# Retimed window schedule, prompt softmax normalisation moved from the vector engine to the scalar engine, one bulk copy of the sample convolution columns, regrouped token transposes

A Trainium2 kernel in raw Bass, reviewed for correctness before it was run.

## The reference

~~~python
import math
import jax, jax.numpy as jnp
from jax import lax
import numpy as np
D_MODEL = 2048
BATCH = 1
SEQ = 512
DEPTH = 2
DEC_BATCH = 8
DEC_SEQ = 4
PAST_LEN = 2048
PAGE_SIZE = 128
N_HEADS = 8
HEAD_DIM = 128
N_KV_HEADS = 2
ATT_W = N_HEADS * HEAD_DIM
KV_W = N_KV_HEADS * HEAD_DIM
N_IDX_HEADS = 16
IDX_DIM = 64
TOPK_MAX = 256
CONV_W = D_MODEL // 2
CONV_K = 31
ROPE_THETA = 500000.0
QBLOCK = 128
EPS = 1e-6
IN_WIDTHS = (ATT_W, KV_W, KV_W, N_IDX_HEADS * IDX_DIM, IDX_DIM, N_IDX_HEADS, ATT_W, 2 * CONV_W, CONV_W, 2 * D_MODEL)
N_IN = sum(IN_WIDTHS)
kernel_name = 'dsa_conformer_gated_hybrid_step'
F32 = jnp.float32
def rms_norm(x, g):
    xf = x.astype(F32)
    y = xf * lax.rsqrt(jnp.mean(xf * xf, axis=-1, keepdims=True) + EPS)
    return (y * g.astype(F32)).astype(x.dtype)
def layer_norm(x, g, b):
    xf = x.astype(F32)
    mu = jnp.mean(xf, axis=-1, keepdims=True)
    xc = xf - mu
    y = xc * lax.rsqrt(jnp.mean(xc * xc, axis=-1, keepdims=True) + EPS)
    return (y * g.astype(F32) + b.astype(F32)).astype(x.dtype)
def rope(x, pos):
    rd = x.shape[-1] // 4
    half = rd // 2
    inv = ROPE_THETA ** (-jnp.arange(half, dtype=F32) / half)
    ang = pos.astype(F32)[:, None] * inv[None, :]
    cos = jnp.cos(ang)[:, None, :]
    sin = jnp.sin(ang)[:, None, :]
    xf = x.astype(F32)
    x1 = xf[..., :half]
    x2 = xf[..., half:rd]
    out = jnp.concatenate([x1 * cos - x2 * sin, x2 * cos + x1 * sin, xf[..., rd:]], axis=-1)
    return out.astype(x.dtype)
def split_in(z):
    offs = []
    acc = 0
    for w in IN_WIDTHS[:-1]:
        acc += w
        offs.append(acc)
    return jnp.split(z, offs, axis=-1)
def dsa_attend(q, qi, wi, k, v, ki, q_pos, top_k):
    b, t = q.shape[:2]
    n_keys = k.shape[1]
    dots = jnp.einsum('bthd,bsd->bths', qi.astype(F32), ki.astype(F32)) * (IDX_DIM ** -0.5)
    score = jnp.einsum('bths,bth->bts', jax.nn.relu(dots), wi.astype(F32))
    visible = jnp.arange(n_keys, dtype=jnp.int32)[None, :] <= q_pos[:, None]
    score = jnp.where(visible[None], score, -jnp.inf)
    _, idx = lax.top_k(score, top_k)
    valid = idx <= q_pos[None, :, None]
    take = jax.vmap(lambda rows, ids: rows[ids])
    kg = take(k, idx).astype(F32)
    vg = take(v, idx).astype(F32)
    qg = q.astype(F32).reshape(b, t, N_KV_HEADS, N_HEADS // N_KV_HEADS, HEAD_DIM)
    s = jnp.einsum('btkgd,btnkd->btkgn', qg, kg) * (HEAD_DIM ** -0.5)
    s = jnp.where(valid[:, :, None, None, :], s, -jnp.inf)
    p = jax.nn.softmax(s, axis=-1)
    o = jnp.einsum('btkgn,btnkd->btkgd', p, vg)
    return o.reshape(b, t, ATT_W).astype(q.dtype)
def attend_blocked(q, qi, wi, k, v, ki, top_k):
    b, s = q.shape[:2]
    nb = s // QBLOCK
    def to_blocks(a):
        return jnp.moveaxis(a.reshape((b, nb, QBLOCK) + a.shape[2:]), 1, 0)
    starts = jnp.arange(nb, dtype=jnp.int32) * QBLOCK
    def one(args):
        qb, qib, wib, s0 = args
        pos = s0 + jnp.arange(QBLOCK, dtype=jnp.int32)
        return dsa_attend(qb, qib, wib, k, v, ki, pos, top_k)
    o = lax.map(one, (to_blocks(q), to_blocks(qi), to_blocks(wi), starts))
    return jnp.moveaxis(o, 0, 1).reshape(b, s, ATT_W)
def mixer_layer(x, c, q_pos, top_k, k_past, v_past, ki_past, conv_past,
                norm_g, w_ada, b_ada, w_in, q_norm_g, k_norm_g, idx_k_norm_g,
                conv_w, conv_b, conv_ln_g, conv_ln_b, w_attn_out, w_conv_out, w_out):
    b, t, _ = x.shape
    mod = jax.nn.silu(c) @ w_ada + b_ada
    shift, scale, gate = jnp.split(mod, 3, axis=-1)
    h = rms_norm(x, norm_g) * (1 + scale[:, None]) + shift[:, None]
    zq, zk, zv, zqi, zki, zwi, zga, zglu, zgc, zmerge = split_in(h @ w_in)
    q = rope(rms_norm(zq.reshape(b, t, N_HEADS, HEAD_DIM), q_norm_g), q_pos)
    k = rope(rms_norm(zk.reshape(b, t, N_KV_HEADS, HEAD_DIM), k_norm_g), q_pos)
    v = zv.reshape(b, t, N_KV_HEADS, HEAD_DIM)
    qi = rope(zqi.reshape(b, t, N_IDX_HEADS, IDX_DIM), q_pos)
    ki = rope(rms_norm(zki, idx_k_norm_g)[:, :, None], q_pos)[:, :, 0]
    wi = zwi * (N_IDX_HEADS ** -0.5)
    if k_past is None:
        attn = attend_blocked(q, qi, wi, k, v, ki, top_k)
    else:
        k_all = jnp.concatenate([k_past.astype(k.dtype), k], axis=1)
        v_all = jnp.concatenate([v_past.astype(v.dtype), v], axis=1)
        ki_all = jnp.concatenate([ki_past.astype(ki.dtype), ki], axis=1)
        attn = dsa_attend(q, qi, wi, k_all, v_all, ki_all, q_pos, top_k)
    y_att = (attn * jax.nn.silu(zga)) @ w_attn_out
    za, zb = jnp.split(zglu, 2, axis=-1)
    u = za * jax.nn.sigmoid(zb)
    if conv_past is None:
        conv_past = jnp.zeros((b, CONV_K - 1, CONV_W), u.dtype)
    conv_in = jnp.concatenate([conv_past.astype(u.dtype), u], axis=1)
    new_conv = conv_in[:, -(CONV_K - 1):]
    d = lax.conv_general_dilated(conv_in, conv_w[:, None, :].astype(u.dtype), window_strides=(1,),
                                 padding='VALID', dimension_numbers=('NWC', 'WIO', 'NWC'),
                                 feature_group_count=CONV_W) + conv_b
    d = layer_norm(d, conv_ln_g, conv_ln_b)
    y_conv = (jax.nn.silu(d) * jax.nn.silu(zgc)) @ w_conv_out
    g_att, g_conv = jnp.split(jax.nn.sigmoid(zmerge), 2, axis=-1)
    out = (g_att * y_att + g_conv * y_conv) @ w_out
    x = x + gate[:, None] * out
    return x, k, v, ki, new_conv
def setup_inputs(seed: int = 0) -> dict:
    key = jax.random.key(seed)
    ks = jax.random.split(key, 24)
    n_pages = PAST_LEN // PAGE_SIZE
    n_phys = (DEC_BATCH * n_pages * 5) // 4
    nrm = jax.random.normal
    page_table = jax.random.permutation(ks[8], n_phys)[:DEC_BATCH * n_pages].reshape(DEC_BATCH, n_pages).astype(jnp.int32)
    return {
        'x_prompt': nrm(ks[0], (BATCH, SEQ, D_MODEL), F32),
        'x_sample': nrm(ks[1], (DEC_BATCH, DEC_SEQ, D_MODEL), F32),
        'c_prompt': nrm(ks[2], (BATCH, D_MODEL), F32),
        'c_sample': nrm(ks[3], (DEC_BATCH, D_MODEL), F32),
        'cache_k': nrm(ks[4], (DEPTH, n_phys, PAGE_SIZE, N_KV_HEADS, HEAD_DIM), F32),
        'cache_v': nrm(ks[5], (DEPTH, n_phys, PAGE_SIZE, N_KV_HEADS, HEAD_DIM), F32),
        'cache_kidx': nrm(ks[6], (DEPTH, n_phys, PAGE_SIZE, IDX_DIM), F32),
        'state_conv': 0.5 * nrm(ks[7], (DEPTH, DEC_BATCH, CONV_K - 1, CONV_W), F32),
        'page_table': page_table,
        'norm_g': 1.0 + 0.02 * nrm(ks[9], (DEPTH, D_MODEL), F32),
        'w_ada': 0.5 * D_MODEL ** -0.5 * nrm(ks[10], (DEPTH, D_MODEL, 3 * D_MODEL), F32),
        'b_ada': 0.01 * nrm(ks[11], (DEPTH, 3 * D_MODEL), F32),
        'w_in': D_MODEL ** -0.5 * nrm(ks[12], (DEPTH, D_MODEL, N_IN), F32),
        'q_norm_g': 1.0 + 0.02 * nrm(ks[13], (DEPTH, HEAD_DIM), F32),
        'k_norm_g': 1.0 + 0.02 * nrm(ks[14], (DEPTH, HEAD_DIM), F32),
        'idx_k_norm_g': 1.0 + 0.02 * nrm(ks[15], (DEPTH, IDX_DIM), F32),
        'conv_w': CONV_K ** -0.5 * nrm(ks[16], (DEPTH, CONV_K, CONV_W), F32),
        'conv_b': 0.01 * nrm(ks[17], (DEPTH, CONV_W), F32),
        'conv_ln_g': 1.0 + 0.02 * nrm(ks[18], (DEPTH, CONV_W), F32),
        'conv_ln_b': 0.01 * nrm(ks[19], (DEPTH, CONV_W), F32),
        'w_attn_out': ATT_W ** -0.5 * nrm(ks[20], (DEPTH, ATT_W, D_MODEL), F32),
        'w_conv_out': CONV_W ** -0.5 * nrm(ks[21], (DEPTH, CONV_W, D_MODEL), F32),
        'w_out': D_MODEL ** -0.5 * nrm(ks[22], (DEPTH, D_MODEL, D_MODEL), F32),
    }
def reference(x_prompt, x_sample, c_prompt, c_sample, cache_k, cache_v, cache_kidx, state_conv, page_table,
              norm_g, w_ada, b_ada, w_in, q_norm_g, k_norm_g, idx_k_norm_g,
              conv_w, conv_b, conv_ln_g, conv_ln_b, w_attn_out, w_conv_out, w_out):
    seq = x_prompt.shape[1]
    dec_batch, dec_seq = x_sample.shape[:2]
    n_pages = page_table.shape[1]
    page = cache_k.shape[2]
    past_len = n_pages * page
    pos_p = jnp.arange(seq, dtype=jnp.int32)
    pos_s = past_len + jnp.arange(dec_seq, dtype=jnp.int32)
    topk_p = min(TOPK_MAX, seq // 4)
    topk_s = min(TOPK_MAX, (past_len + dec_seq) // 4)
    xp, xs = x_prompt, x_sample
    kps, vps, kips, cps, kss, vss, kiss, css = [], [], [], [], [], [], [], []
    for l in range(DEPTH):
        lp = (norm_g[l], w_ada[l], b_ada[l], w_in[l], q_norm_g[l], k_norm_g[l], idx_k_norm_g[l],
              conv_w[l], conv_b[l], conv_ln_g[l], conv_ln_b[l], w_attn_out[l], w_conv_out[l], w_out[l])
        xp, kp, vp, kip, cp = mixer_layer(xp, c_prompt, pos_p, topk_p, None, None, None, None, *lp)
        k_past = cache_k[l][page_table].reshape(dec_batch, past_len, N_KV_HEADS, HEAD_DIM)
        v_past = cache_v[l][page_table].reshape(dec_batch, past_len, N_KV_HEADS, HEAD_DIM)
        ki_past = cache_kidx[l][page_table].reshape(dec_batch, past_len, IDX_DIM)
        xs, ks_, vs_, kis_, cs_ = mixer_layer(xs, c_sample, pos_s, topk_s, k_past, v_past, ki_past, state_conv[l], *lp)
        kps.append(kp); vps.append(vp); kips.append(kip); cps.append(cp)
        kss.append(ks_); vss.append(vs_); kiss.append(kis_); css.append(cs_)
    return (xp, xs, jnp.stack(kps), jnp.stack(vps), jnp.stack(kips), jnp.stack(cps),
            jnp.stack(kss), jnp.stack(vss), jnp.stack(kiss), jnp.stack(css))
_drawn_inputs = setup_inputs
def setup_inputs(seed=0):
    import zlib
    import numpy as np
    out = dict(_drawn_inputs(seed))
    spreads = {}
    factors = {'cache_k': 4.664,
     'cache_v': 3.641,
     'cache_kidx': 3.973,
     'norm_g': 2.694,
     'b_ada': 3.951,
     'q_norm_g': 8.0,
     'k_norm_g': 2.905,
     'idx_k_norm_g': 2.765,
     'conv_b': 8.0,
     'conv_ln_g': 8.0,
     'conv_ln_b': 8.0}
    for name, (base, spread) in spreads.items():
        noise = np.random.default_rng([zlib.crc32(name.encode()), seed]).standard_normal(out[name].shape)
        drawn = base * np.exp(spread * noise) if base else spread * noise
        out[name] = __import__('jax').numpy.asarray(drawn.astype(out[name].dtype))
    for name, factor in factors.items():
        out[name] = (out[name] * factor).astype(out[name].dtype)
    return out
~~~

## The kernel before

This version passed the check below.

Parts that the change does not touch are left out, as marked.

~~~python
from contextlib import ExitStack
import concourse.bass as bass
from concourse import mybir
F32 = mybir.dt.float32
F32R = mybir.dt.float32r
I32 = mybir.dt.int32
ACT = mybir.ActivationFunctionType
ALU = mybir.AluOpType
AX_X = mybir.AxisListType.X
ds = bass.ds
P = 128
DEPTH, DM, SEQ, SEQS, STEPS = 2, 2048, 512, 8, 4
NS = SEQS * STEPS
TOK = SEQ + NS
HALF = TOK // 2
KT = DM // P
PAST, PAGE = 2048, 128
PAGES = PAST // PAGE
NKEY = PAST + STEPS
HEADS, HD, KVH, IH, ID = 8, 128, 2, 16, 64
GROUP = HEADS // KVH
ATT, KVW, CW_, TAPS = HEADS * HD, KVH * HD, DM // 2, 31
HIST = TAPS - 1
TOPK_P = min(256, SEQ // 4)
TOPK_S = min(256, NKEY // 4)
EPS = 1e-6
NEG = -3.0e38
BIG = 1.0e30
QT = SEQ // P
CT_ = CW_ // P
C_Q = 0
C_K = C_Q + ATT
C_V = C_K + KVW
C_QI = C_V + KVW
C_KI = C_QI + IH * ID
C_WI = C_KI + ID
C_GA = C_WI + IH
C_GLU = C_GA + ATT
C_GC = C_GLU + 2 * CW_
C_MG = C_GC + CW_
N_KI, N_QI, N_K, N_V, N_Q, N_GLU, N_MA, N_GC, N_MB, N_GA, N_MG, N_OUT, NG = 0, 1, 5, 6, 7, 11, 19, 27, 31, 39, 43, 51, 59
SETS = 67
CHUNKS = DEPTH * NG * 4
R_NORM, R_BADA, R_QG, R_KG, R_IG, R_CB, R_LG, R_LB, N_PAR = 0, 16, 64, 65, 66, 67, 75, 83, 91
T_ID, T_ONE, T_ONE64, T_SWQ, T_SWI, T_TRI, T_TRIB, T_EXP = (P * i for i in range(8))
T_UMS = T_EXP + P
T_COMB = T_UMS + STEPS
T_ROWS = T_COMB + 9
N_CON = 1072
T_CQ, T_SQ, T_CI, T_SI = (N_CON + i * TOK for i in range(4))
T_MASK = N_CON + 4 * TOK
N_TAB = T_MASK + 2 * SEQS * NS
H_TOK = 3
H_DOTS = 8
H_QI = 41
H_KX = 68
H_KTAIL = H_KX + 32
H_SUM = 112
H_TOPP = 125
H_LP = 142
H_AS = 198
A_STEP = 6
H_COMB = H_AS + A_STEP * 7 + 10
def tables():
    import numpy as np
    t = np.zeros((P, N_TAB), np.float32)
    t[:, T_ID:T_ID + P] = np.eye(P)
    t[:, T_ONE:T_ONE + P] = 1.0
    for a in range(2):
        t[64 * a:64 * a + 64, T_ONE64 + 64 * a:T_ONE64 + 64 * a + 64] = 1.0
    pos = np.concatenate([np.arange(SEQ), np.tile(PAST + np.arange(STEPS), SEQS)]).astype(np.float32)
    for dim, swap, cos, sin in ((HD, T_SWQ, T_CQ, T_SQ), (ID, T_SWI, T_CI, T_SI)):
        half = dim // 8
        inv = np.float32(500000.0) ** (-(np.arange(half, dtype=np.float32) / np.float32(half)))
        ang = (pos[:, None] * inv[None, :].astype(np.float32)).astype(np.float32)
        c, s = np.cos(ang).T, np.sin(ang).T
# ... lines 77 to 117 left out
W_LANDED = []
# ... lines 119 to 124 left out
ADA_FIRST = 64
ADA_ALL = 192
def ada_slot(d):
    return d % 7 if d < ADA_FIRST else 4 + (d - ADA_FIRST) % 3
def ada_landed_at(d):
    return 16 * sum(1 for x in range(d + 1) if ada_slot(x) == ada_slot(d))
def ada_range(n, i, half):
    p = 4 * (n - N_MG - 1) + i
    if p < 0:
        return range(0)
    a, b = ((ADA_FIRST + (3 * x if x <= 8 else 24 + 2 * (x - 8))) for x in (p, p + 1))
    mid = a + (b - a + 1) // 2
    return range(a, mid) if half == 0 else range(mid, b)
def taps_by(h):
    if h < H_DOTS:
        return 0
    if h < 40:
        return h - 7
    return min(CT_ * TAPS, 32 + 3 * (h - 39))
def halves_p(h):
    return max(0, min(3 * 16, 3 * (h - H_TOPP + 1)))
def halves_s(h):
    if h < H_LP:
        return 0
    if h < H_LP + 28:
        return h - H_LP + 1
    return min(64, 28 + (4 * (h - H_LP - 27) + 2) // 3)
H_BIAS = next(h for h in range(256) if halves_s(h) == 64)
P_UNITS = [(qt, g, hp) for qt in range(QT) for g in range(KVH) for hp in range(2)]
def p_start(w):
    return H_LP + (w if w < 8 else 8 + 2 * (w - 8))
def p_part(l, w, part):
    return l * 24 + (w if w < 8 else 8 + 2 * (w - 8) + part)
def turn_at(b, j):
    return H_AS + A_STEP * b + (0, 1, 3, 4)[j]
def logits_at(b):
    return H_AS + A_STEP * b + 5
def ptail_at(b):
    return logits_at(b) + 1
def pturn_at(b):
    return logits_at(b) + 2
def values_at(b):
    return logits_at(b) + 3
TT = [(0, P), (P, P), (2 * P, P), (3 * P, P), (SEQ, NS)]
QOFF = [0, P, 3 * P, 6 * P]
NPR = 10 * P
def trunk_kernel(nc, x_prompt, x_sample, c_prompt, c_sample, cache_k, cache_v, cache_kidx, state_conv, page_table,
# ... lines 172 to 175 left out
    with ExitStack() as ctx:
        x_spill = nc.dram_tensor("x_spill", [P, KT, TOK], F32).ap()
        gate_spill = nc.dram_tensor("gate_spill", [P, 2 * KT, TOK], F32).ap()
        yc_spill = nc.dram_tensor("yc_spill", [P, CT_, TOK], F32).ap()
        bias_spill = nc.dram_tensor("bias_spill", [NS, NKEY], F32).ap()
        def at(word, name, shape, dt=F32):
            assert word % 8 == 0
            with ExitStack() as area:
                if word:
                    area.enter_context(nc.sbuf_tensor(f"gap_{name}", [P, word], F32))
                return area.enter_context(nc.sbuf_tensor(name, shape, dt))
# ... lines 187 to 204 left out
        C = 28904
# ... lines 206 to 284 left out
        acc = ctx.enter_context(nc.psum_tensor("acc", [P, 4, 512], F32))
        aux = ctx.enter_context(nc.psum_tensor("aux", [P, 4, 512], F32))
# ... lines 287 to 290 left out
        def samp(ap):
            return ap.rearrange("p (b t) -> p b t", t=STEPS)
        def accv(m):
            return acc[:, 2 * m:2 * m + 2, 0:HALF]
        def ada_place(d):
            return raw[:, ada_slot(d)] if ada_slot(d) < 4 else ada_ring[:, ada_slot(d) - 4]
        names = """w_landed0 w_landed1 w_landed2 w_landed3 w_hi w_lo w_used m0_done acc0_free acc1_free
            tables_in params_in rows_in cs_in x_turned x_copied c_turned c_zeroed c_ready params_turned params_ready eps_set
            sq_ready ssq_added ssq_ps rstd_x hs_ready hs_hi h_lo h_mid h_hi x_first x_kept0 x_kept1
            ada_landed0 ada_landed1 ada_landed2 ada_landed3 ada_landed4 ada_landed5 ada_landed6 ada_used ada_rowed mod_turned mod_done
            aux_ready swap_used std_ready rope_done tok_turned tok_done tok_stored
            dots_ready relu_done score_done diag_done kx_landed0 kx_landed1 kx_turned kx_copied sdots_ready srelu_done mixed sc_ready sc_moved
            state_in0 state_in1 state_used state_taken u_done u_turned u_copied u_stored0 u_stored1 state_copied
            mean_in mean_ps mean_done cent_done csq_done cvar_in var_ps cstd_done ln_done silu_done gc_done yc_stored yc_back
            gate_stored0 gate_stored1 gate_stored2 gate_stored3 ga_used
            bias_done bias_stored logits_p praw_done exp_p p_ready ptr_p ptc_p pv_p ao_p
            k_landed0 k_landed1 k_landed2 k_turned k_cp_a k_cp_b qblk_done logits_s brep_in0 brep_in1 sraw_done exp_s ps_ready pts_ps pts_done
            v_landed0 v_landed1 v_landed2 v_landed3 pv_s o_done peaks_ps peaks_done part_exp part_done part_ps w_done attn_ps ao_s
            ag_done split_hi split_lo gcv_in gat_in merged m_hi_done m_lo_done x_old_in0 x_old_in1 x_new_done
            y_turned y_copied ys_copied y_stored0 y_stored1 dve""".split()
        sems = {n: ctx.enter_context(nc.semaphore(n)) for n in names}
        S = type("Sems", (), sems)
        w_landed = [S.w_landed0, S.w_landed1, S.w_landed2, S.w_landed3]
        acc_free = [S.acc0_free, S.acc1_free]
        ada_landed = [S.ada_landed0, S.ada_landed1, S.ada_landed2, S.ada_landed3, S.ada_landed4, S.ada_landed5, S.ada_landed6]
        kx_landed, state_in, u_stored = [S.kx_landed0, S.kx_landed1], [S.state_in0, S.state_in1], [S.u_stored0, S.u_stored1]
        gate_stored = [S.gate_stored0, S.gate_stored1, S.gate_stored2, S.gate_stored3]
        k_landed, v_landed = [S.k_landed0, S.k_landed1, S.k_landed2], [S.v_landed0, S.v_landed1, S.v_landed2, S.v_landed3]
        brep_in, x_old_in, y_stored = [S.brep_in0, S.brep_in1], [S.x_old_in0, S.x_old_in1], [S.y_stored0, S.y_stored1]
        block = ctx.enter_context(nc.Block())
        class Steps:
# ... lines 322 to 334 left out
        def _(sp):
# ... lines 336 to 403 left out
            def load_v(l, b, j):
                sp.wait_ge(S.ao_p, 16 * (l + 1))
                need(sp, S.pv_s, 8 * l + b)
                load_pages(sp, [v_page[j][:, g, :] for g in range(4)], cache_v[l].rearrange("g p h d -> g p (h d)"), b,
                           [4 * j + g for g in range(4)], v_landed[j])
            def load_bias(l, b):
                if b < 2:
                    sp.wait_ge(S.bias_stored, 16 * (l + 1))
                else:
                    sp.wait_ge(S.sraw_done, 8 * l + b - 1)
# ... lines 414 to 457 left out
            def window(l, h):
# ... lines 459 to 472 left out
                if h == H_BIAS + H_BIAS % 2:
                    sp.wait_ge(S.bias_done, l + 1)
                    sp.dma_start(bias_spill, sc_s[:, :]).then_inc(S.bias_stored, 16)
                    load_bias(l, 0)
                    load_bias(l, 1)
# ... lines 478 to 597 left out
        def _(act):
            def hi(m):
# ... lines 600 to 602 left out
                need(act, S.w_used, m - 1)
                act.activation(w_hi_t[:, m % 2], raw[:, m % 4], ACT.Copy).then_inc(S.w_hi, 1)
            def done(l, n, m):
                if m == 0:
# ... lines 607 to 612 left out
            def evict(l, n, m):
                if n < N_GLU:
                    done(l, n, m)
                    if n == N_KI and m == 1:
                        act.activation(pair(wi_new[:, :]), acc[0:IH, 2:4, 0:HALF], ACT.Copy, scale=IH ** -0.5 * ID ** -0.5).then_inc(acc_free[1], 1)
                        return
                    if n == N_QI and m == 0:
# ... lines 620 to 623 left out
                    if gain is None:
                        act.activation(pair(stage[:, m, :]), accv(m), ACT.Copy).then_inc(acc_free[m], 1)
                    else:
                        act.activation(pair(stage[:, m, :]), accv(m), ACT.Copy, scale=par[:, l, gain:gain + 1])
# ... lines 628 to 661 left out
                elif n < N_OUT:
                    k = 2 * (n - N_MG) + m
                    act.wait_ge(S.merged, 16 * l + k + 1)
                    if k == 0:
                        act.wait_ge(S.split_lo, 16 * l + 16)
                    act.activation(m_hi[:, k, :], tmp[:, m, :], ACT.Copy).then_inc(S.m_hi_done, 1)
                elif l < DEPTH - 1:
                    k = 2 * (n - N_OUT) + m
                    act.wait_ge(S.x_new_done, 16 * l + k + 1)
                    square(l + 1, k)
            def row_copy(e):
                act.wait_ge(S.ada_used, 4 * e + 4)
                need(act, S.mod_turned, e - 1)
                act.activation(rows[:, e % 2, :], aux[:, e % 2, 0:256], ACT.Copy).then_inc(S.ada_rowed, 1)
            def layer_input(l, tiles):
                if 0 in tiles:
                    act.wait_ge(S.ssq_ps, l + 1)
                    act.activation(pair(rstd[:, :]), aux[:, 2:4, 0:HALF], ACT.Sqrt, scale=1.0 / DM, bias=eps[:, :]).then_inc(S.rstd_x, 1)
                    act.wait_ge(S.hs_ready, l + 1)
                    act.activation(act_hi[:, :, SEQ:TOK], hs_t[:, 0], ACT.Copy).then_inc(S.hs_hi, 1)
                for k in tiles:
                    act.wait_ge(S.h_mid, 16 * l + k + 1)
                    act.activation(act_hi[:, k, 0:SEQ], h_t[:, k % 4, :], ACT.Identity, bias=mod[:, l, k, 0:1]).then_inc(S.h_hi, 1)
            def window(l, h):
# ... lines 686 to 691 left out
                for c in range(CT_):
                    if h == 8 * c + 12:
# ... lines 694 to 696 left out
                        need(act, u_stored[c % 2], 128 * l + 32 * (c // 2))
                        act.activation(u_tok[:, c % 2], aux[0:NS, 3, 256:512].rearrange("p (h n) -> p h n", h=2), ACT.Copy).then_inc(S.u_copied, 1)
                b, s = divmod(h - H_KX, 4)
                if 0 <= b < SEQS:
                    if s == 0:
                        act.wait_ge(S.kx_turned, 8 * l + b + 1)
                        act.activation(kx_t[:, :, :], aux[:, 0:2, :], ACT.Copy).then_inc(S.kx_copied, 1)
                    elif s <= 2:
                        f = 17 * l + 2 * b + s
# ... lines 706 to 713 left out
                if s == 2:
                    act.wait_ge(S.mean_ps, l + 1)
                    act.activation(pair(ln_mean[:, :]), aux[:, 0:2, 0:HALF], ACT.Copy, scale=1.0 / CW_).then_inc(S.mean_done, 1)
                if 3 <= s < 7:
                    for c in (2 * s - 6, 2 * s - 5):
                        act.wait_ge(S.cent_done, 8 * l + c + 1)
                        if c >= 2:
                            act.wait_ge(S.cvar_in, 8 * l + c - 1)
                        act.activation(ln_sq[:, c % 2, :], conv[:, c, :], ACT.Square).then_inc(S.csq_done, 1)
                if s == 8:
                    act.wait_ge(S.var_ps, l + 1)
                    act.activation(pair(ln_rstd[:, :]), aux[:, 0:2, 0:HALF], ACT.Sqrt, scale=1.0 / CW_, bias=eps[:, :]).then_inc(S.cstd_done, 1)
                if 9 <= s < 13:
                    for c in (2 * s - 18, 2 * s - 17):
                        act.wait_ge(S.ln_done, 8 * l + c + 1)
                        act.activation(conv[:, c, :], conv[:, c, :], ACT.Silu, scale=par[:, l, R_LG + c:R_LG + c + 1],
                                       bias=par[:, l, R_LB + c:R_LB + c + 1]).then_inc(S.silu_done, 1)
                for w, (qt, g, hp) in enumerate(P_UNITS):
                    if h == p_start(w):
                        n = P * (qt + 1)
                        act.wait_ge(S.praw_done, 16 * l + w + 1)
                        for x in range(2):
                            last = act.activation(probs_p[:, w % 2, x, 0:n], probs_p[:, w % 2, x, 0:n], ACT.Exp,
                                                  bias=npeak_p[:, w % 2, x:x + 1], accum_out=sum_p[:, w % 2, x:x + 1])
                        last.then_inc(S.exp_p, 1)
                    for part in range(2 if qt >= 2 else 1):
                        if h == p_start(w) + 2 + part:
                            f = p_part(l, w, part)
                            n = 256 * min(2, qt + 1 - 2 * part)
                            act.wait_ge(S.ptr_p, f + 1)
                            if w >= 1 and part == 0:
                                act.wait_ge(S.pv_p, p_part(l, w - 1, 0) + 1)
                            if w >= 9 and part == 1:
                                act.wait_ge(S.pv_p, p_part(l, w - 1, 1) + 1)
                            act.activation(pt_p[:, part, 0:n], aux[:, 2, 0:n], ACT.Copy).then_inc(S.ptc_p, 1)
                for b in range(SEQS):
                    for j in range(4):
                        if h == turn_at(b, j):
                            q = 32 * l + 4 * b + j
                            act.wait_ge(S.k_turned, q + 1)
                            if b >= 1:
                                act.wait_ge(S.logits_s, 8 * l + b)
                            else:
                                act.wait_ge(S.bias_stored, 16 * l + 16)
                            act.activation(k_t[:, j, 0, :], aux[:, 0, :], ACT.Copy).then_inc(S.k_cp_a, 1)
                    if h == logits_at(b):
                        act.wait_ge(S.sraw_done, 8 * l + b + 1)
                        act.activation(probs_s[:, :], probs_s[:, :], ACT.Exp, bias=npeak_s[:, b:b + 1],
                                       accum_out=sum_s[:, b:b + 1]).then_inc(S.exp_s, 1)
                    if h == pturn_at(b):
                        act.wait_ge(S.pts_ps, 8 * l + b + 1)
                        need(act, S.pv_s, 8 * l + b)
                        act.activation(pt_s[:, :], aux[:, 2, :], ACT.Copy)
                        act.activation(pt_tail[:, :], aux[0:NS, 3, 8:8 + P], ACT.Copy).then_inc(S.pts_done, 1)
                if h == H_COMB:
                    act.wait_ge(S.peaks_done, l + 1)
                    act.activation(part_t[:, :], part_t[:, :], ACT.Exp).then_inc(S.part_exp, 1)
            def split(l, k):
                if k < 8:
                    act.wait_ge(S.yc_back, 32 * l + 32)
                    act.wait_ge(S.w_used, w_chunk(l, N_MG - 1, k // 4) + 1)
                    act.activation(act_hi[:, k, :], yc[:, k, :], ACT.Copy).then_inc(S.split_hi, 1)
                else:
                    act.wait_ge(S.ag_done, l + 1)
                    act.wait_ge(S.w_used, w_chunk(l, N_MG - 1, k // 4) + 1)
                    act.activation(act_hi[:, k, :], q_att[:, k - 8, :], ACT.Copy).then_inc(S.split_hi, 1)
            def y_copy(c):
                s = c % 2
# ... lines 782 to 811 left out
            for k in range(KT):
                row_copy(k)
                act.wait_ge(S.x_turned, k + 1)
                act.activation(x_v[:, k, 0:SEQ], acc[:, 2 * (k % 2), :], ACT.Copy).then_inc(S.x_copied, 1)
                act.activation(x_v[:, k, SEQ:TOK], acc[:, 2 * (k % 2) + 1, 0:NS], ACT.Copy).then_inc(S.x_copied, 1)
                if k == 0:
                    act.wait_ge(S.eps_set, 1)
# ... lines 819 to 837 left out
        def _(pe):
# ... lines 839 to 891 left out
                        out = aux[:, 2, t0:t0 + n] if t < 4 else aux[0:n, 3, 0:P]
                        last = pe.transpose(out, stage[:, m, t0:t0 + n], ident)
                else:
                    if g == N_KI or g >= N_K:
                        j = 0 if g == N_KI else 1 + m if g == N_K else 3 + 2 * (g - N_Q) + m
                        need(pe, S.std_ready, 11 * l + j)
                        fp32_pair(0, con[:, T_ONE64:T_ONE64 + P] if g == N_KI else ones, stage[:, 2 + m, :])
                    sw = T_SWI if g < N_K else T_SWQ
                    last = fp32_pair(2, con[:, sw:sw + P], stage[:, m, :])
                last.then_inc(S.aux_ready, 1)
            def turn_tok(l):
                pe.wait_ge(S.rope_done, 21 * l + 21)
                pe.wait_ge(S.swap_used, 21 * l + 21)
                pe.wait_ge(S.std_ready, 11 * l + 11)
                for t, (t0, n) in enumerate(TT):
                    main = t < 4
                    for h in range(KVH):
                        out = aux[:, h, t0:t0 + n] if main else aux[0:n, 3, P * h:P * h + P]
                        pe.transpose(out, k_new[:, h, t0:t0 + n], ident)
                    out = aux[:, 2, ID * t:ID * t + ID] if main else aux[0:n, 3, 256:256 + ID]
                    pe.transpose(out, ki_new[0:ID, t0:t0 + n], ident[0:ID, 0:ID])
                    if main:
                        pe.transpose(aux[:, 2, 256 + IH * t:256 + IH * t + IH], wi_new[:, t0:t0 + n], ident[0:IH, 0:IH])
                pe.matmul(aux[:, 3, 320:320 + NS], con[0:IH, T_EXP:T_EXP + P], wi_new[:, SEQ:TOK], start=True, stop=True).then_inc(S.tok_turned, 1)
            def dots_p(l, u):
                qt, j = divmod(u, 8)
                n = P * (qt + 1)
                if u == 0:
                    pe.wait_ge(S.tok_done, l + 1)
                need(pe, S.relu_done, 32 * l + u)
                for h in range(2):
                    last = pe.matmul(aux[:, h, 0:n], qi[64 * h:64 * h + 64, j, qt * P:qt * P + P],
                                     ki_new[64 * h:64 * h + 64, 0:n], start=True, stop=True)
                last.then_inc(S.dots_ready, 1)
            def turn_state(l, c):
                pe.wait_ge(state_in[c % 2], 64 * l + 16 * (c // 2 + 1))
                need(pe, S.state_taken, 8 * l + c)
                need(pe, S.u_copied, 8 * l + c)
# ... lines 930 to 934 left out
            def turn_u(l, c):
# ... lines 936 to 938 left out
                pe.transpose(aux[0:HIST, 3, 256:256 + P], conv[:, c + 1, SEQ:SEQ + HIST], ident)
                pe.transpose(aux[0:NS, 3, 256 + P:512], u_s[:, c % 2, :], ident).then_inc(S.u_turned, 1)
            def turn_kx(l, b):
                pe.wait_ge(kx_landed[b % 2], 256 * (4 * l + b // 2 + 1))
# ... lines 943 to 969 left out
            def mix_tail(l):
# ... lines 971 to 974 left out
                last.then_inc(S.mixed, 1)
            def logits_p(l, w):
                qt, g, hp = P_UNITS[w]
                n = P * (qt + 1)
                if w == 0:
                    pe.wait_ge(S.cstd_done, l + 1)
                else:
                    pe.wait_ge(S.praw_done, 16 * l + w)
                for x in range(2):
                    last = pe.matmul(aux[:, x, 0:n], q_att[:, GROUP * g + 2 * hp + x, qt * P:qt * P + P], k_new[:, g, 0:n], start=True, stop=True)
                last.then_inc(S.logits_p, 1)
            def turn_p(l, w, part):
                qt = P_UNITS[w][0]
                pe.wait_ge(S.p_ready, 16 * l + w + 1)
                if w == 0:
                    pe.wait_ge(S.sc_ready, l + 1)
                need(pe, S.ptc_p, p_part(l, w, part))
                for kk in range(2 * part, min(2 * part + 2, qt + 1)):
                    for x in range(2):
                        c0 = 256 * (kk - 2 * part) + P * x
                        last = pe.transpose(aux[:, 2, c0:c0 + P], probs_p[:, w % 2, x, kk * P:kk * P + P], ident)
                last.then_inc(S.ptr_p, 1)
            def values_p(l, w, part):
                qt, g, _ = P_UNITS[w]
                pe.wait_ge(S.ptc_p, p_part(l, w, part) + 1)
                if part == 0:
                    need(pe, S.ao_p, 16 * l + w)
                for kk in range(2 * part, min(2 * part + 2, qt + 1)):
                    c0 = 256 * (kk - 2 * part)
                    last = pe.matmul(aux[:, 3, 0:256], v_tok[:, kk, g * HD:(g + 1) * HD], pt_p[:, part, c0:c0 + 256],
                                     start=kk == 0, stop=kk == qt)
                last.then_inc(S.pv_p, 1)
            def turn_k(l, b, j):
                q = 32 * l + 4 * b + j
# ... lines 1009 to 1011 left out
                if b == 0 and j == 0:
                    pe.wait_ge(S.praw_done, 16 * l + 16)
                for g in range(KVH):
                    for kk in range(4):
                        last = pe.transpose(aux[:, g, P * kk:P * kk + P], k_ring[:, q % 3, kk, g * HD:(g + 1) * HD], ident)
                last.then_inc(S.k_turned, 1)
            def logits_s(l, b):
# ... lines 1019 to 1021 left out
                if b == 0:
                    pe.wait_ge(S.ptc_p, 24 * (l + 1))
                    pe.wait_ge(S.ao_p, 16 * (l + 1))
                else:
                    pe.wait_ge(S.pts_done, 8 * l + b)
# ... lines 1027 to 1035 left out
            def turn_s(l, b):
                pe.wait_ge(S.ps_ready, 8 * l + b + 1)
                for kk in range(4):
                    pe.transpose(aux[:, 2, P * kk:P * kk + P], probs_s[:, P * kk:P * kk + P], ident)
                pe.transpose(aux[0:NS, 3, 8:8 + P], p_tail[:, :], ident).then_inc(S.pts_ps, 1)
            def values_s(l, b):
                pe.wait_ge(S.pts_done, 8 * l + b + 1)
# ... lines 1043 to 1050 left out
            def window(l, h):
# ... lines 1052 to 1098 left out
                if h == H_COMB:
                    pe.wait_ge(S.exp_s, 8 * l + 8)
                    pe.transpose(aux[0:SEQS, 2, 0:P], peak_s[:, :], ident)
                    pe.transpose(aux[0:SEQS, 2, P:2 * P], sum_s[:, :], ident).then_inc(S.peaks_ps, 1)
                if h == H_COMB + 2:
                    pe.wait_ge(S.part_done, l + 1)
                    pe.transpose(aux[:, 2, 256:256 + SEQS], part_z[:, :], ident[0:SEQS, 0:SEQS]).then_inc(S.part_ps, 1)
                if h == H_COMB + 3:
                    pe.wait_ge(S.w_done, l + 1)
# ... lines 1108 to 1174 left out
        def _(dve):
# ... lines 1176 to 1190 left out
            def layer_input(l):
# ... lines 1192 to 1212 left out
                else:
                    dve.wait_ge(S.x_kept0, 96)
                    dve.wait_ge(S.x_kept1, 32)
                dve.tensor_tensor(t0, t1, steps(mod[:, l, 0:16, 1:9]), ALU.add).then_inc(S.hs_ready, 1)
                def mid(k):
                    if k >= 4:
# ... lines 1219 to 1322 left out
            def tap(l, t):
                c, k = divmod(t, TAPS)
                d = conv[:, c, 0:SEQ]
                out = d if k % 2 == 0 else d_odd[:, 0:SEQ]
                src, w = conv[:, c + 1, k:k + SEQ], cw[:, l, c, k:k + 1]
                if k == 0:
                    st.wait()
                    if c >= 1:
                        dve.wait_ge(S.u_turned, 8 * l + c)
                    st.then(dve.tensor_scalar(out, src, w, par[:, l, R_CB + c:R_CB + c + 1], ALU.mult, ALU.add))
                elif k == 1:
                    st.then(dve.tensor_scalar(out, src, w, None, ALU.mult))
                else:
                    st.wait(back=1)
                    st.then(dve.scalar_tensor_tensor(out=out, in0=src, scalar=w, in1=out, op0=ALU.mult, op1=ALU.add))
                if k == TAPS - 1:
                    st.wait()
                    st.then(dve.tensor_tensor(d, d, d_odd[:, 0:SEQ], ALU.add))
                    st.then(dve.tensor_copy(conv[:, c, SEQ:TOK], d_s[:, c, :]))
            def turn_qi(l):
                dve.wait_ge(S.tok_stored, 96 * (l + 1))
                st.then(dve.memset(qi_blk[:, :, :], 0.0))
                st.wait()
                dve.wait_ge(S.rope_done, 21 * l + 21)
                for p in range(2):
                    for h in range(2):
                        src = qi[64 * h:64 * h + 64, :, SEQ:TOK].rearrange("p j (b t) -> p b j t", t=STEPS)
                        c0 = 64 * p + 32 * h
                        last = dve.tensor_copy(qi_blk[64 * p:64 * p + 64, :, c0:c0 + 32].rearrange("p b (j t) -> p b j t", t=STEPS), src)
                last.then_inc(S.diag_done, 1)
            def as_bias(work, scores):
                st.then(dve.tensor_tensor(scores, work, scores, ALU.is_equal))
                st.wait()
                return dve.tensor_scalar(scores, scores, -BIG, None, ALU.mult)
# ... lines 1357 to 1369 left out
            def top_s(l, x):
# ... lines 1371 to 1379 left out
                if x == 63:
                    st.wait()
                    as_bias(work_s[:, :], sc_s[:, :]).then_inc(S.bias_done, 1)
            def softmax_p(l, w):
                qt, s = P_UNITS[w][0], w % 2
                n = P * (qt + 1)
                dve.wait_ge(S.logits_p, 16 * l + w + 1)
                if w >= 2:
                    dve.wait_ge(S.ptr_p, p_part(l, w - 2, 1 if w - 2 >= 8 else 0) + 1)
                st.wait()
                for x in range(2):
                    st.then(dve.tensor_tensor_reduce(out=probs_p[:, s, x, 0:n], in0=aux[:, x, 0:n], in1=bias_p[:, QOFF[qt]:QOFF[qt] + n],
                                                     scale=HD ** -0.5, scalar=NEG, op0=ALU.add, op1=ALU.max, accum_out=peak_p[:, s, x:x + 1]))
                st.wait()
                dve.tensor_scalar(npeak_p[:, s, :], peak_p[:, s, :], -1.0, None, ALU.mult).then_inc(S.praw_done, 1)
            def norm_p(l, w):
                n, s = P * (P_UNITS[w][0] + 1), w % 2
                dve.wait_ge(S.exp_p, 16 * l + w + 1)
                st.then(dve.reciprocal(rsum_p[:, s, :], sum_p[:, s, :]))
                st.wait()
                for x in range(2):
                    last = dve.tensor_scalar(probs_p[:, s, x, 0:n], probs_p[:, s, x, 0:n], rsum_p[:, s, x:x + 1], None, ALU.mult)
                last.then_inc(S.p_ready, 1)
            def keep_p(l, w):
                qt, g, hp = P_UNITS[w]
                dve.wait_ge(S.pv_p, p_part(l, w, 1 if w >= 8 else 0) + 1)
                h0 = GROUP * g + 2 * hp
                dve.tensor_copy(q_att[:, h0:h0 + 2, qt * P:qt * P + P], aux[:, 3, 0:256].rearrange("p (h n) -> p h n", h=2)).then_inc(S.ao_p, 1)
            def turn_q(l):
                dve.wait_ge(S.yc_stored, 64 * (l + 1))
                dve.wait_ge(S.u_turned, 8 * l + 8)
                st.then(dve.memset(q_blk[:, :, :, :], 0.0))
                for s in range(2):
                    st.then(dve.memset(bias_s[s][0:96, 512:516], -BIG))
                st.wait()
                for g in range(KVH):
                    src = q_att[:, GROUP * g:GROUP * g + GROUP, SEQ:TOK].rearrange("p j (b t) -> p b j t", t=STEPS)
                    last = dve.tensor_copy(q_blk[:, :, g, 16 * g:16 * g + 16].rearrange("p b (j t) -> p b j t", t=STEPS), src)
                last.then_inc(S.qblk_done, 1)
            def keep_k(l, b, j):
# ... lines 1420 to 1422 left out
                else:
                    dve.wait_ge(S.bias_stored, 16 * l + 16)
                dve.tensor_copy(k_t[:, j, 1, :], aux[:, 1, :]).then_inc(S.k_cp_b, 1)
            def softmax_s(l, b):
# ... lines 1427 to 1431 left out
                st.wait()
                dve.tensor_scalar(npeak_s[:, b:b + 1], peak_s[:, b:b + 1], -1.0, None, ALU.mult).then_inc(S.sraw_done, 1)
            def tail_s(l, b):
                st.then(dve.memset(p_tail[:, :], 0.0))
# ... lines 1436 to 1461 left out
                st.wait()
                dve.tensor_tensor(part_z[:, :].rearrange("b (j r) -> b j r", j=4), part_t[:, :].rearrange("b (j r) -> b j r", j=4),
                                  z_t[:, :].unsqueeze(1).to_broadcast([SEQS, 4, NS]), ALU.mult).then_inc(S.part_done, 1)
            def weights(l):
                dve.wait_ge(S.part_ps, l + 1)
                dve.tensor_tensor(w_rows[:, :, :], con[:, T_ROWS:T_ROWS + NS].unsqueeze(1).to_broadcast([P, SEQS, NS]),
                                  bc(aux[:, 2, 256:256 + SEQS], NS), ALU.mult).then_inc(S.w_done, 1)
            def keep_s(l):
                dve.wait_ge(S.attn_ps, l + 1)
                for b in range(SEQS):
                    ins = dve.tensor_copy(q_att[:, :, SEQ + STEPS * b:SEQ + STEPS * b + STEPS],
                                          aux[:, 3, NS * b:NS * b + NS].rearrange("p (h t) -> p h t", t=STEPS))
                ins.then_inc(S.ao_s, 1)
            def normalise(l, s):
                if s == 0:
                    st.wait()
                    dve.wait_ge(S.sc_moved, 64 * (l + 1))
                    for a in range(2):
                        dve.wait_ge(u_stored[a], 128 * (l + 1))
                    st.then(dve.tensor_tensor(ln_sum[:, :], conv[:, 0, :], conv[:, 1, :], ALU.add))
                    for c in range(2, CT_):
                        st.wait()
                        ins = dve.tensor_tensor(ln_sum[:, :], ln_sum[:, :], conv[:, c, :], ALU.add)
                        st.then(ins) if c < CT_ - 1 else ins.then_inc(S.mean_in, 1)
                if 3 <= s < 7:
                    if s == 3:
                        dve.wait_ge(S.mean_done, l + 1)
                    for c in (2 * s - 6, 2 * s - 5):
                        dve.tensor_tensor(conv[:, c, :], conv[:, c, :], ln_mean[:, :], ALU.subtract).then_inc(S.cent_done, 1)
                if 4 <= s < 8:
                    for c in (2 * s - 8, 2 * s - 7):
# ... lines 1493 to 1503 left out
                if 9 <= s < 13:
                    for c in (2 * s - 18, 2 * s - 17):
                        dve.tensor_tensor(conv[:, c, :], conv[:, c, :], ln_rstd[:, :], ALU.mult).then_inc(S.ln_done, 1)
            def window(l, h):
                for c in range(CT_):
# ... lines 1509 to 1518 left out
                if h == H_KTAIL + 2:
                    dve.wait_ge(S.mixed, 17 * l + 17)
                    st.then(dve.tensor_copy(sc4[:, :], aux[:, 3, :]))
                    dve.tensor_tensor(sc_s[:, PAST:NKEY], aux[0:NS, 2, 256:256 + STEPS], con[0:NS, T_UMS:T_UMS + STEPS], ALU.min).then_inc(S.sc_ready, 1)
                normalise(l, h - H_SUM)
                for w in range(16):
# ... lines 1525 to 1556 left out
            def gated_conv(l, n, m):
                t = 2 * (n - N_GC) + m
                dve.wait_ge(acc_free[m], acc_set(l, n) + 1)
                dve.wait_ge(S.silu_done, 8 * l + t + 1)
                dve.tensor_tensor(conv[:, t, :], conv[:, t, :], gate[:, t % 4, :], ALU.mult).then_inc(S.gc_done, 1)
            def gated_attn(l, n, m):
                t = 2 * (n - N_GA) + m
                dve.wait_ge(acc_free[m], acc_set(l, n) + 1)
                if t == 0:
                    dve.wait_ge(S.ao_p, 16 * l + 16)
                dve.tensor_tensor(q_att[:, t, 0:SEQ], q_att[:, t, 0:SEQ], gate[:, t % 4, 0:SEQ], ALU.mult)
                dve.tensor_copy(ga_s[:, t, :], gate[:, t % 4, SEQ:TOK]).then_inc(S.ga_used, 1)
# ... lines 1569 to 1656 left out
            st.then(dve.tensor_copy(par[:, :, :].rearrange("p l n -> p (l n)"), aux[:, 2, 0:DEPTH * N_PAR]))
            dve.tensor_copy(cw[:, :, :, :].rearrange("p l j k -> p (l j k)"), aux[:, 3, 0:DEPTH * CT_ * TAPS]).then_inc(S.params_ready, 1)
            st.wait()
            for e in range(ADA_FIRST // 4):
# ... lines 1661 to 1673 left out
_INS = ['x_prompt', 'x_sample', 'c_prompt', 'c_sample', 'cache_k', 'cache_v', 'cache_kidx', 'state_conv', 'page_table',
        'norm_g', 'w_ada', 'b_ada', 'w_in', 'q_norm_g', 'k_norm_g', 'idx_k_norm_g', 'conv_w', 'conv_b', 'conv_ln_g',
        'conv_ln_b', 'w_attn_out', 'w_conv_out', 'w_out']
_OUTS = [(1, SEQ, DM), (SEQS, STEPS, DM), (DEPTH, 1, SEQ, KVH, HD), (DEPTH, 1, SEQ, KVH, HD), (DEPTH, 1, SEQ, ID),
         (DEPTH, 1, HIST, CW_), (DEPTH, SEQS, STEPS, KVH, HD), (DEPTH, SEQS, STEPS, KVH, HD), (DEPTH, SEQS, STEPS, ID),
         (DEPTH, SEQS, HIST, CW_)]
def kernel(**inputs):
# ... lines 1681 to 1686 left out
    for name in _INS:
        a = _np.ascontiguousarray(inputs[name])
        arrays[f"in_{name}_dram"] = a
        args.append(nc.dram_tensor(f"in_{name}_dram", a.shape, _mybir.dt.from_np(a.dtype), kind="ExternalInput").ap())
    t = tables()
    arrays["in_table_dram"] = t
    args.append(nc.dram_tensor("in_table_dram", t.shape, _mybir.dt.from_np(t.dtype), kind="ExternalInput").ap())
    for i, shape in enumerate(_OUTS):
        args.append(nc.dram_tensor(f"out_{i}_dram", shape, _mybir.dt.float32, kind="ExternalOutput").ap())
# ... lines 1696 to 1699 left out
~~~

## The change

The change rebalances the engines during the long projection phase. The prompt softmax keeps its reciprocal on the vector engine but applies it with a scalar-engine `Copy` using a per-partition scale, handed over through a new semaphore, `rsum_done`. Eight small copies of `d_s` into `conv` become one copy just before the layer norm. The convolution taps, top-k halves and phase starts are respaced to fit the new loads, and the transposes in `turn_tok` are grouped by operand shape.

~~~diff
--- before.py
+++ after.py
@@ -49,17 +49,17 @@
 N_CON = 1072
 T_CQ, T_SQ, T_CI, T_SI = (N_CON + i * TOK for i in range(4))
 T_MASK = N_CON + 4 * TOK
 N_TAB = T_MASK + 2 * SEQS * NS
-H_TOK = 3
+H_TOK = 5
 H_DOTS = 8
 H_QI = 41
 H_KX = 68
 H_KTAIL = H_KX + 32
-H_SUM = 112
-H_TOPP = 125
-H_LP = 142
-H_AS = 198
+H_SUM = 117
+H_TOPP = 130
+H_LP = 146
+H_AS = 200
 A_STEP = 6
 H_COMB = H_AS + A_STEP * 7 + 10
 def tables():
     import numpy as np
@@ -139,17 +139,19 @@
     if h < H_DOTS:
         return 0
     if h < 40:
         return h - 7
-    return min(CT_ * TAPS, 32 + 3 * (h - 39))
+    if h < 64:
+        return 32 + 2 * (h - 39)
+    return min(CT_ * TAPS, 80 + 16 * (h - 63) // 5)
 def halves_p(h):
     return max(0, min(3 * 16, 3 * (h - H_TOPP + 1)))
 def halves_s(h):
     if h < H_LP:
         return 0
     if h < H_LP + 28:
         return h - H_LP + 1
-    return min(64, 28 + (4 * (h - H_LP - 27) + 2) // 3)
+    return min(64, 28 + (3 * (h - H_LP - 27) + 1) // 2)
 H_BIAS = next(h for h in range(256) if halves_s(h) == 64)
 P_UNITS = [(qt, g, hp) for qt in range(QT) for g in range(KVH) for hp in range(2)]
 def p_start(w):
     return H_LP + (w if w < 8 else 8 + 2 * (w - 8))
@@ -302,9 +304,9 @@
             dots_ready relu_done score_done diag_done kx_landed0 kx_landed1 kx_turned kx_copied sdots_ready srelu_done mixed sc_ready sc_moved
             state_in0 state_in1 state_used state_taken u_done u_turned u_copied u_stored0 u_stored1 state_copied
             mean_in mean_ps mean_done cent_done csq_done cvar_in var_ps cstd_done ln_done silu_done gc_done yc_stored yc_back
             gate_stored0 gate_stored1 gate_stored2 gate_stored3 ga_used
-            bias_done bias_stored logits_p praw_done exp_p p_ready ptr_p ptc_p pv_p ao_p
+            bias_done bias_stored logits_p praw_done exp_p rsum_done p_ready ptr_p ptc_p pv_p ao_p
             k_landed0 k_landed1 k_landed2 k_turned k_cp_a k_cp_b qblk_done logits_s brep_in0 brep_in1 sraw_done exp_s ps_ready pts_ps pts_done
             v_landed0 v_landed1 v_landed2 v_landed3 pv_s o_done peaks_ps peaks_done part_exp part_done part_ps w_done attn_ps ao_s
             ag_done split_hi split_lo gcv_in gat_in merged m_hi_done m_lo_done x_old_in0 x_old_in1 x_new_done
             y_turned y_copied ys_copied y_stored0 y_stored1 dve""".split()
@@ -735,8 +737,14 @@
                         for x in range(2):
                             last = act.activation(probs_p[:, w % 2, x, 0:n], probs_p[:, w % 2, x, 0:n], ACT.Exp,
                                                   bias=npeak_p[:, w % 2, x:x + 1], accum_out=sum_p[:, w % 2, x:x + 1])
                         last.then_inc(S.exp_p, 1)
+                    if h == p_start(w) + 1:
+                        n = P * (qt + 1)
+                        act.wait_ge(S.rsum_done, 16 * l + w + 1)
+                        for x in range(2):
+                            last = act.activation(probs_p[:, w % 2, x, 0:n], probs_p[:, w % 2, x, 0:n], ACT.Copy, scale=rsum_p[:, w % 2, x:x + 1])
+                        last.then_inc(S.p_ready, 1)
                     for part in range(2 if qt >= 2 else 1):
                         if h == p_start(w) + 2 + part:
                             f = p_part(l, w, part)
                             n = 256 * min(2, qt + 1 - 2 * part)
@@ -903,16 +911,16 @@
                 pe.wait_ge(S.rope_done, 21 * l + 21)
                 pe.wait_ge(S.swap_used, 21 * l + 21)
                 pe.wait_ge(S.std_ready, 11 * l + 11)
                 for t, (t0, n) in enumerate(TT):
-                    main = t < 4
                     for h in range(KVH):
-                        out = aux[:, h, t0:t0 + n] if main else aux[0:n, 3, P * h:P * h + P]
+                        out = aux[:, h, t0:t0 + n] if t < 4 else aux[0:n, 3, P * h:P * h + P]
                         pe.transpose(out, k_new[:, h, t0:t0 + n], ident)
-                    out = aux[:, 2, ID * t:ID * t + ID] if main else aux[0:n, 3, 256:256 + ID]
+                for t, (t0, n) in enumerate(TT):
+                    out = aux[:, 2, ID * t:ID * t + ID] if t < 4 else aux[0:n, 3, 256:256 + ID]
                     pe.transpose(out, ki_new[0:ID, t0:t0 + n], ident[0:ID, 0:ID])
-                    if main:
-                        pe.transpose(aux[:, 2, 256 + IH * t:256 + IH * t + IH], wi_new[:, t0:t0 + n], ident[0:IH, 0:IH])
+                for t, (t0, n) in enumerate(TT[:4]):
+                    pe.transpose(aux[:, 2, 256 + IH * t:256 + IH * t + IH], wi_new[:, t0:t0 + n], ident[0:IH, 0:IH])
                 pe.matmul(aux[:, 3, 320:320 + NS], con[0:IH, T_EXP:T_EXP + P], wi_new[:, SEQ:TOK], start=True, stop=True).then_inc(S.tok_turned, 1)
             def dots_p(l, u):
                 qt, j = divmod(u, 8)
                 n = P * (qt + 1)
@@ -1337,9 +1345,8 @@
                     st.then(dve.scalar_tensor_tensor(out=out, in0=src, scalar=w, in1=out, op0=ALU.mult, op1=ALU.add))
                 if k == TAPS - 1:
                     st.wait()
                     st.then(dve.tensor_tensor(d, d, d_odd[:, 0:SEQ], ALU.add))
-                    st.then(dve.tensor_copy(conv[:, c, SEQ:TOK], d_s[:, c, :]))
             def turn_qi(l):
                 dve.wait_ge(S.tok_stored, 96 * (l + 1))
                 st.then(dve.memset(qi_blk[:, :, :], 0.0))
                 st.wait()
@@ -1392,15 +1399,11 @@
                                                      scale=HD ** -0.5, scalar=NEG, op0=ALU.add, op1=ALU.max, accum_out=peak_p[:, s, x:x + 1]))
                 st.wait()
                 dve.tensor_scalar(npeak_p[:, s, :], peak_p[:, s, :], -1.0, None, ALU.mult).then_inc(S.praw_done, 1)
             def norm_p(l, w):
-                n, s = P * (P_UNITS[w][0] + 1), w % 2
+                s = w % 2
                 dve.wait_ge(S.exp_p, 16 * l + w + 1)
-                st.then(dve.reciprocal(rsum_p[:, s, :], sum_p[:, s, :]))
-                st.wait()
-                for x in range(2):
-                    last = dve.tensor_scalar(probs_p[:, s, x, 0:n], probs_p[:, s, x, 0:n], rsum_p[:, s, x:x + 1], None, ALU.mult)
-                last.then_inc(S.p_ready, 1)
+                dve.reciprocal(rsum_p[:, s, :], sum_p[:, s, :]).then_inc(S.rsum_done, 1)
             def keep_p(l, w):
                 qt, g, hp = P_UNITS[w]
                 dve.wait_ge(S.pv_p, p_part(l, w, 1 if w >= 8 else 0) + 1)
                 h0 = GROUP * g + 2 * hp
@@ -1473,8 +1476,10 @@
                                           aux[:, 3, NS * b:NS * b + NS].rearrange("p (h t) -> p h t", t=STEPS))
                 ins.then_inc(S.ao_s, 1)
             def normalise(l, s):
                 if s == 0:
+                    st.wait()
+                    st.then(dve.tensor_copy(conv[:, 0:CT_, SEQ:TOK], d_s[:, :, :]))
                     st.wait()
                     dve.wait_ge(S.sc_moved, 64 * (l + 1))
                     for a in range(2):
                         dve.wait_ge(u_stored[a], 128 * (l + 1))
~~~

## The check

The check is the build for the chip, then a run in the instruction-level simulator with its race detector on. The run must end, and the outputs must be finite and agree with the reference within bounds. The ways it can end:

A. it passes
B. a data race: two accesses to the same memory (SBUF, PSUM or DRAM) that nothing orders, a PSUM bank conflict among them
C. a semaphore race: a wait that different increments can meet, or an increment or clear that is not ordered with a wait and can change what the wait sees
D. deadlock or hang: instructions wait on each other for ever, whether the build finds the cycle, the simulator stops, or the run times out
E. NaN or inf turns up in an output or on the way
F. wrong values: finite, but they differ from the reference by more than the check allows
G. a read of memory that was never written or still holds another tile's data, or an access out of bounds
H. the build refuses the kernel: no space, an operand or instruction that the hardware rules do not allow, or a check of the builder such as low-precision accumulation
I. the chip stops the program with an error

## The review, before the run

**Softmax normalisation on ScalarE (most new synchronisation).**
- Read after write on `probs_p`: the `Copy` reads what `Exp` wrote on the same engine. It waits for `rsum_done` at 16l+w+1. DVE raises that only after `dve.wait_ge(S.exp_p, 16 * l + w + 1)`, so completion of `Exp` is observed by semaphore.
- `rsum_p[:, s]` is rewritten at w+2. DVE's `softmax_p(w+2)` first waits for `ptr_p` of w. PE reaches that after `p_ready(w)`, which is now the `Copy`'s own increment. The same chain protects `probs_p` from being overwritten.
- `sum_p` is rewritten by `Exp(w+2)`, after ACT has waited for `rsum_done(w)`.
- Counts: `rsum_done` and `p_ready` each rise 16 times per layer, from one engine each, against waits of 16l+w+1.
- `Copy` with a pointer scale already appears in `evict` (`scale=par[:, l, gain:gain + 1]`). The arithmetic is the same fp32 multiply.
- The semaphore list grows to about 151, below the 256 on the core, of which some are reserved.

**Deadlock in that chain.**
- At one h the ACT loop ascends in w, so the order is transpose copy of w-1, `Copy(w)`, `Exp(w+1)`.
- `Copy(w)` now sits behind the transpose copy of w-1. The only user of `p_ready(w)`, `turn_p(w)`, already had `need(pe, S.ptc_p, p_part(l, w, part))`, so this adds no new constraint there.
- For w >= 9, part 1 of w-1 lands at `p_start(w)+1`, ahead of `Copy(w)`. PE orders that transpose before `turn_p(w)`.
- `norm_p(w)` needs only `exp_p(w)`. ACT already waited on DVE at the same h for `praw_done`, at every residue of h mod 8.

**Bulk copy of `d_s`.**
- It writes `conv[:, 0:CT_, SEQ:TOK]`. PE's `turn_u` reads `conv[:, c + 1, SEQ:SEQ + HIST]` from slots 1 to 8.
- Tap 0 of tile 7 waited for `u_turned` at 8l+7, which covers slots 1 to 7. Slot 8 is not written.
- Last-tap reads reach column 541 and are closed by the first `st.wait()`. The second `st.wait()` orders the copy before the `ln_sum` adds. The Trainium skill's "VectorE: DVE Perf Modes" says program order alone does not make a same-engine read-after-write safe, and here the wait is present.
- `d_s[:, 7, :]` was already live until about h=111. The whole tensor now lives to 117.
- `d_odd` reuse is still covered by `st.wait()` at k=0.

**Schedule arithmetic.**
- Taps: 80 at h=63. 80+16·53//5 passes 248 at h=116, before `H_SUM`=117. The new count never exceeds the old one at the same h, so no tap outruns its input.
- Layer norm uses 117 to 129, and `H_TOPP` is 130. `halves_p` reaches 48 at 145, before `H_LP`=146. The first units are for qt=0.
- `silu` ends at 129. The first `gated_conv` group starts at 128 and evicts near its end, and it waits for `silu_done` anyway.
- `halves_s` reaches 64 at `H_LP`+51=197. SP stores the bias at 198 (the rounding suggests SP uses even steps). `H_AS`=200 waits for `bias_stored`. `H_LP` and `H_AS` keep their parity.
- `H_TOK`=5 stays ahead of `H_DOTS`=8, whose first unit waits for `tok_done`.

**`turn_tok`.** The same transposes run with the same outputs under the same three initial waits. The order between disjoint destinations does not matter, and the final matmul still carries `tok_turned`.

**Least trust.** `H_COMB` moves from 250 to 252. If the windows are the 32 groups from `N_GLU` to `N_MG` at eight steps each, the last h is 255. The visible PE steps end at `H_COMB + 3` = 255, which just fits. The call to `keep_s` is hidden. At +4 it would never run and the layer would hang. Stages elsewhere share one h across engines (`logits_at`, `H_COMB`), which points to +3. A second unseen place is PE's first `turn_state`, which must not wait for `tok_done` ahead of h=5. Its `u_copied` dependence puts it at about 8c+5 or later.

Chances: A 0.80, B 0.05, C 0.01, D 0.07, E 0.01, F 0.03, G 0.02, H 0.01, I 0.00.

Forecast: A

## The result

The version passed the check. It also gave the right result on a Trainium2 chip.

## An earlier try

An earlier version of this change deadlocked:

~~~text
DeadlockException: Deadlock detected!
simulate(): machine quiescent with 22 timeline(s) still parked — deadlock:
  core 0 I-14048: parked on SemWait { wait: SyncWait { sync_type: semaphore, id: 104, ant_name: Some("w_hi"), wait_mode: sem_ge_imm, wait_value: Some(147), wait_reg: None }, receive_overhead_ns: 35 }
  core 0 I-14050: parked on DeviceAcquire { device: Engine { engine: Pool, component: WAIT_STAGE }, role: OTHER, parts: DeviceParts { mask: 65535, mode: 0 } }
  core 0 I-14052: parked on DeviceAcquire { device: Engine { engine: Pool, component: WAIT_STAGE }, role: OTHER, parts: DeviceParts { mask: 65535, mode: 0 } }
  core 0 I-14054: parked on DeviceAcquire { device: Engine { engine: Pool, component: WAIT_STAGE }, role: OTHER, parts: DeviceParts { mask: 65535, mode: 0 } }
  core 0 I-14056: parked on DeviceAcquire { device: Engine { engine: Pool, component: WAIT_STAGE }, role: OTHER, parts: DeviceParts { mask: 65535, mode: 0 } }
  core 0 I-14058: parked on DeviceAcquire { device: Engine { engine: Pool, component: WAIT_STAGE }, role: OTHER, parts: DeviceParts { mask: 65535, mode: 0 } }
[cut]
~~~

From that version to this one:

~~~diff
--- before.py
+++ after.py
@@ -144,19 +144,19 @@
         return 32 + 2 * (h - 39)
     return min(CT_ * TAPS, 80 + 16 * (h - 63) // 5)
 def halves_p(h):
     return max(0, min(3 * 16, 3 * (h - H_TOPP + 1)))
 def halves_s(h):
     if h < H_LP:
         return 0
     if h < H_LP + 28:
         return h - H_LP + 1
-    return min(64, 28 + (4 * (h - H_LP - 27) + 2) // 3)
+    return min(64, 28 + (3 * (h - H_LP - 27) + 1) // 2)
 H_BIAS = next(h for h in range(256) if halves_s(h) == 64)
 P_UNITS = [(qt, g, hp) for qt in range(QT) for g in range(KVH) for hp in range(2)]
 def p_start(w):
     return H_LP + (w if w < 8 else 8 + 2 * (w - 8))
 def p_part(l, w, part):
     return l * 24 + (w if w < 8 else 8 + 2 * (w - 8) + part)
 def turn_at(b, j):
     return H_AS + A_STEP * b + (0, 1, 3, 4)[j]
 def logits_at(b):
~~~

## Which parts matter

Each of these was run through the same check:

- the change without its part at lines 53 to 53 (from `H_TOK = 3`) of the kernel before: passed the check
- the change without its part at lines 739 to 739 (from `for part in range(2 if qt >= 2 else 1):`) of the kernel before: deadlocked ("DeadlockException: Deadlock detected! / simulate(): machine quiescent with 22 timeline(s) still parked — deadlock: /   core 0 I-13996: parked on SemWait { wait: SyncWait { sync_type: semaphore, id: 104, ant_name: Some("w_hi"), wait_mode: sem_ge_imm, wait_value: Some(121), wait_reg: None }, receive_overhead_ns: 35 }")
- the change without its part at lines 1396 to 1477 (from `n, s = P * (P_UNITS[w][0] + 1), w % 2`) of the kernel before: read memory that it had not written, or went out of bounds ("RuntimeError: Attempt to read data for sbuf tensor conv (id: 69) accessed memory that's potentially conflicting with /   - cs (line 188, ")

## Why

**Bias handover at the start of the decode attention.** This place has the strongest evidence, because the earlier try differs only in `halves_s`.
- With `H_LP` = 146, the earlier formula reaches 64 when (4x+2)//3 is at least 36, so x = 27 and `H_BIAS` = 146+27+27 = 200. SP's test `h == H_BIAS + H_BIAS % 2` is then also 200. `turn_at(0, 0)` is `H_AS` = 200 as well.
- Three things meet at one step: DVE's last half, which raises `bias_done`; SP's store, which waits for `bias_done` and raises `bias_stored`; and the first key copies, which wait for `bias_stored`.
- ACT shows that wait in its `turn_at` branch. DVE shows it in `keep_k` as `dve.wait_ge(S.bias_stored, 16 * l + 16)`.
- With the new formula, (3x+1)//2 reaches 36 at x = 24, so `H_BIAS` = 197. SP stores at 198, two steps before 200. The kernel before had the same gap of two: 196 against 198.

The exact ring is not settled. If DVE calls `keep_k` at `turn_at(b, j)`, where ACT does its half of the copy (the call is left out), it runs both `top_s` and `keep_k` at step 200 in the earlier try. If `keep_k` comes first there, DVE waits for a store that needs its own later `bias_done`. The order inside that part of DVE's window is left out, and the parked list is cut.

The stall position does fit. The parked wait is for `w_hi` 147, against 121 in the run without the ScalarE `Copy`. That is 26 chunks, or 52 steps at two steps per chunk (four chunks per group, eight steps per group, inferred). The run without the `Copy` should stop ACT at `p_start(0) + 2` = 148, and 148+52 = 200.

**Softmax scaling on ScalarE.**
- ACT waits for `rsum_done` at 16l+w+1, DVE raises it after `exp_p`, and the `Copy` now raises `p_ready`. PE's `turn_p` waits for `p_ready`, and DVE's `softmax_p(w+2)` waits for `ptr_p` of w before it reuses the slot.
- Without ACT's part, nothing raises `p_ready`. In code order PE then stands at `turn_p` for unit 0, and ACT stands at its later `ptr_p` wait. The run deadlocked.

**Sample columns of `conv`.**
- The single copy from `d_s` now stands between two `st.wait()` calls at `s == 0`, before the `ln_sum` adds read `conv[:, 0, :]`.
- All taps are done by then: `taps_by` gives 246 at h = 115 and 248 at 116, and `H_SUM` is 117.
- `turn_u` reads slots 1 to 8. DVE waits for `u_turned` at 8l+7 before tap 0 of tile 7, which covers slots 1 to 7, and the copy writes only slots 0 to 7.
- The run without lines 1396 to 1477 lost this copy while the old one in `tap` was already gone. It read part of `conv` that conflicts with `cs`, which fits columns of `SEQ:TOK` not yet written. The same run kept the old `norm_p`, which never raises `rsum_done`, but the read failed first.

**Smaller items.** `H_TOK` = 5 is not needed to pass the check: the run with 3 passed. `halves_p` reaches 48 at 145, one step before `H_LP`. Moving `H_TOPP`, `H_SUM` or the `turn_tok` regrouping alone was not run.

## On a chip

The version also gave the right result on a Trainium2 chip, so no difference from the simulator is shown. Same-engine reads of fresh results still need care: the Trainium skill's "VectorE: DVE Perf Modes" reports stale values on silicon, in the cases it measured, when no semaphore stands between two consecutive dependent vector instructions. By the code, the new copy from `d_s` has `st.wait()` on both sides, and ACT's `Copy` waits for `rsum_done`.

## The review in hindsight

The forecast of A was right. The step that decided it is the worked schedule line: "`halves_s` reaches 64 at `H_LP`+51=197. SP stores the bias at 198 [...] `H_AS`=200 waits for `bias_stored`." The earlier try had 200 against 200 here and deadlocked, and its stall position fits this place, so those three numbers were the ones to compute.

The review also closed the two other places that the runs show to be load-bearing. It followed `p_ready` to its new producer on ACT, and it placed the `d_s` copy between the taps and the `ln_sum` adds.

One real flaw is in the ranking. The review gave least trust to `H_COMB + 3` = 255 as the last step, and listed the bias handover as one line of arithmetic. It did not say that a gap of zero would be dangerous, although `keep_k` puts a wait for `bias_stored` on the same engine that raises `bias_done`.

## What to carry to other kernels

When a hand-timed schedule is moved, recompute every producer's last step and every consumer's first step with numbers, rounding included. Here a gap of two steps passed and a gap of zero deadlocked. When a stage moves to another engine, check that the semaphore its consumers wait on is raised by the new engine as often per trip as their waits count; without the new producer the kernel hung. When many small writes become one later write, check that waits order it before the first full-width read and after the last reads of the bytes it overwrites.
